# A change to a kernel

A Trainium2 kernel in Tile. Each change is traced through the code before it is run; then its result is given, and at the end why.

## The inputs

From the reference program:

~~~python
D_MODEL = 1024
BATCH = 1
SEQ = 2048
DEPTH = 1
MIX_WIDTH = D_MODEL
SB_WIDTH = D_MODEL // 2
SB_HEADS = 8
SB_HEAD_DIM = SB_WIDTH // SB_HEADS
POOL_WIDTH = MIX_WIDTH - SB_WIDTH
POOL_WINDOWS = (2, 4, 8, 16)
POOL_GROUPS = len(POOL_WINDOWS)
POOL_GROUP_DIM = POOL_WIDTH // POOL_GROUPS
IN_WIDTH = 3 * SB_WIDTH + POOL_WIDTH
D_FF = -(-8 * D_MODEL // (3 * 256)) * 256
Q_BLOCK = 128
N_MOD = 6
EPS = 1e-6
kernel_name = "hybrid_stickbreak_pool_block"
_drawn_inputs = setup_inputs
def setup_inputs(seed: int = 0) -> dict:
    key = jax.random.key(seed)
    ks = jax.random.split(key, 16)
    f32 = jnp.float32
    def nrm(k, shape, fan_in):
        return jax.random.normal(k, shape, f32) * fan_in ** -0.5
    def gain(k):
        return 1.0 + 0.05 * jax.random.normal(k, (DEPTH, D_MODEL), f32)
    return {
        "x": jax.random.normal(ks[0], (BATCH, SEQ, D_MODEL), f32),
        "c": jax.random.normal(ks[1], (BATCH, D_MODEL), f32),
        "w_cond": nrm(ks[2], (DEPTH, D_MODEL, N_MOD * D_MODEL), D_MODEL),
        "b_cond": 0.01 * jax.random.normal(ks[3], (DEPTH, N_MOD * D_MODEL), f32),
        "g_mix_pre": gain(ks[4]),
        "g_mix_post": gain(ks[5]),
        "w_in": nrm(ks[6], (DEPTH, D_MODEL, IN_WIDTH), D_MODEL),
        "w_pool": nrm(ks[7], (DEPTH, POOL_GROUPS, POOL_GROUP_DIM, POOL_GROUP_DIM), POOL_GROUP_DIM),
        "pool_scale": 1.0 + 0.1 * jax.random.normal(ks[8], (DEPTH, POOL_WIDTH), f32),
        "w_out": nrm(ks[9], (DEPTH, MIX_WIDTH, D_MODEL), MIX_WIDTH),
        "g_ffn_pre": gain(ks[10]),
        "g_ffn_post": gain(ks[11]),
        "w_gate": nrm(ks[12], (DEPTH, D_MODEL, D_FF), D_MODEL),
        "w_up": nrm(ks[13], (DEPTH, D_MODEL, D_FF), D_MODEL),
        "w_down": nrm(ks[14], (DEPTH, D_FF, D_MODEL), D_FF),
    }
def setup_inputs(seed=0):
    import zlib
    import numpy as np
    out = dict(_drawn_inputs(seed))
    spreads = {}
    factors = {'b_cond': 3.724}
    for name, (base, spread) in spreads.items():
        noise = np.random.default_rng([zlib.crc32(name.encode()), seed]).standard_normal(out[name].shape)
        drawn = base * np.exp(spread * noise) if base else spread * noise
        out[name] = __import__('jax').numpy.asarray(drawn.astype(out[name].dtype))
    for name, factor in factors.items():
        out[name] = (out[name] * factor).astype(out[name].dtype)
    return out
~~~

## The kernel

This version passes the check below. Parts that the changes do not touch are left out, as marked.

~~~python
import itertools
from contextlib import ExitStack
import concourse.bass as bass
import concourse.tile as tile
from concourse import mybir
from concourse.masks import make_identity
from concourse._compat import with_exitstack
F32 = mybir.dt.float32
F32R = mybir.dt.float32r
AF = mybir.ActivationFunctionType
ALU = mybir.AluOpType
ET = mybir.EngineType
PSUM = bass.MemoryType.PSUM
DRAM = bass.MemoryType.DRAM
P = 128
S = 2048
D = 1024
KC = D // P
HK = KC // 2
# ... lines 20 to 28 left out
EPS = 1e-6
# ... lines 30 to 39 left out
def block_kernel(ctx, tc, x, c, w_cond, b_cond, g_mix_pre, g_mix_post, w_in, w_pool,
                 pool_scale, w_out, g_ffn_pre, g_ffn_post, w_gate, w_up, w_down, out):
# ... lines 42 to 49 left out
    def split(hi, lo, src, low=nc.vector):
        nc.scalar.copy(hi, src)
        low.tensor_tensor(lo, src, raw(hi), ALU.subtract)
    def rows(w):
        return w.rearrange("(kc p) n -> p kc n", p=P)
    def mm3(ps, terms, first=True, last=True):
        n = len(terms)
        for i, ((lh, ll), (rh, rl)) in enumerate(terms):
            nc.tensor.matmul(ps, lh, rh, start=first and i == 0, stop=False)
            nc.tensor.matmul(ps, lh, rl, start=False, stop=False)
            nc.tensor.matmul(ps, ll, rh, start=False, stop=last and i == n - 1)
    def open_pool(stack, name, bufs=1, side=None):
# ... lines 62 to 64 left out
    const = ctx.enter_context(tc.tile_pool(name="const", bufs=1))
# ... lines 66 to 81 left out
    ident = const.tile([P, P], F32, tag="ident", name="ident")
    make_identity(nc, ident)
    mhalf = const.tile([P, 1], F32, tag="mhalf", name="mhalf")
    nc.vector.memset(mhalf, -0.5)
    sumsq = const.tile([P, 2 * KC], F32, tag="sumsq", name="sumsq")
    mods = {n: const.tile([P, KC], F32, tag=n, name=n) for n in ("af", "bf")}
    mods["bm"], mods["am"] = sumsq[:, 0:KC], sumsq[:, KC:]
    def lay_out(pool, tags, pad):
        for tag, bufs, words in tags:
# ... lines 91 to 96 left out
    def rstd_of(pool, ss, name):
        v = pool.tile([P, 1], F32, tag="rs_v", bufs=2, name=f"{name}_v")
        nc.vector.tensor_scalar(v, ss, 1.0 / D, EPS, ALU.mult, ALU.add)
        r = pool.tile([P, 1], F32, tag="rs_r", bufs=4, name=f"{name}_r")
        nc.gpsimd.tensor_tensor(r, v, mhalf, ALU.pow)
        return r
    def modulated_t(pool, new_ps, xs, a, b, name):
        for half in range(2):
            pt = new_ps(f"{name}_pt{half}")
            for j in range(4):
                kc = 4 * half + j
                nc.tensor.transpose(pt[:, j * P:(j + 1) * P], xs[:, kc * P:(kc + 1) * P], ident)
            h32 = ft("tr", f"{name}_h{half}", (P, 4, P)) if pool is fx else pool.tile([P, 4, P], F32, tag="h32", bufs=4, name=f"{name}_h{half}")
            for j in range(4):
                kc = 4 * half + j
                if half:
                    nc.scalar.activation(h32[:, j, :], pt[:, j * P:(j + 1) * P], AF.Identity,
                                         bias=b[:, kc:kc + 1], scale=a[:, kc:kc + 1])
                else:
                    nc.vector.tensor_scalar(h32[:, j, :], pt[:, j * P:(j + 1) * P],
                                            a[:, kc:kc + 1], b[:, kc:kc + 1], ALU.mult, ALU.add)
# ... lines 118 to 131 left out
    def bank_cycle(*tags):
        tags = itertools.cycle(tags)
        return lambda name: psum(next(tags), 1, name)
# ... lines 135 to 139 left out
    zero = c1.tile([P, 1], F32, tag="zero", name="zero")
    nc.vector.memset(zero, 0.0)
# ... lines 142 to 144 left out
    colv = c1.tile([P, 68], F32, tag="colv", name="colv")
# ... lines 146 to 149 left out
    wsp = open_pool(hts, "wsp", bufs=2, side="right")
# ... lines 151 to 154 left out
    tokp = open_pool(pro, "tok", bufs=2, side="right")
    lay_out(tokp, (("ss", 2, 1), ("rs_v", 2, 1), ("rs_r", 4, 1)), 64)
# ... lines 157 to 159 left out
    lows = []
# ... lines 161 to 164 left out
    def cond_step(acc, kc, wc):
        if kc == 0:
            nc.vector.tensor_scalar_mul(acc, wc, cs[:, 0:1])
        else:
            nc.vector.scalar_tensor_tensor(acc, wc, cs[:, kc:kc + 1], acc, ALU.mult, ALU.add)
# ... lines 170 to 173 left out
    def column_part(acc, part, dst):
        ps = t_ps(f"cp{part}")
        for kc in range(KC):
            nc.tensor.matmul(ps[:, kc:kc + 1], acc[:, kc * P:(kc + 1) * P], ones[:, 0:1],
                             start=True, stop=True)
        nc.vector.tensor_tensor(dst, ps[:, 0:KC], colv[:, part * KC:(part + 1) * KC], ALU.add)
    def plus_one_times(dst, g0):
        nc.vector.scalar_tensor_tensor(dst, dst, 1.0, colv[:, g0:g0 + KC], ALU.add, ALU.mult)
    def gate_part(acc, part, g_post, dst):
        hi, lo = (tokp.tile([P, D], F32R, tag=tag, name=f"gs{part}{tag}") for tag in ("xt", "xs"))
# ... lines 184 to 186 left out
        for _ in range(5):
# ... lines 188 to 197 left out
    def bias_load(part):
        gate_bias[part] = b = cond.tile([1, D], F32, tag="brow", bufs=1, name=f"br{part}")
        nc.sync.dma_start(b, b_cond[0:1, part * D:(part + 1) * D])
    def load_ahead():
        while ahead_wc and len(coming_wc) <= 3:
            p, k = ahead_wc.pop(0)
            coming_wc.append(cond_load(p, k, new_wc(f"wc{p}_{k}") if k < 6 else spare[:, k - 6]))
    def cond_sums(part, acc):
        for kc in range(KC):
            load_ahead()
            wc = coming_wc.pop(0)
            if kc < 6:
                cond_step(acc, kc, wc)
            else:
                nc.scalar.mul(wc, wc, cs[:, kc:kc + 1])
                other = wc if kc == 6 else other
                if kc == 7:
                    nc.gpsimd.tensor_tensor(wc, wc, other, ALU.add)
                    last_sum[part] = wc
            if kc == 5 and part in (2, 5):
                nc.vector.tensor_tensor(acc[0:1, :], acc[0:1, :], gate_bias[part], ALU.add)
# ... lines 219 to 221 left out
    def cond_end(part, acc):
        yield
        yield
        nc.vector.tensor_tensor(acc, acc, last_sum.pop(part), ALU.add)
        for _ in range(1 if part in (2, 5) else 6):
            yield
        if part in (2, 5):
            yield from gate_part(acc, part, *((g_mix_post, gmd) if part == 2 else (g_ffn_post, gfd)))
        else:
            column_part(acc, part, mods["bf" if part == 3 else "af"])
            if part == 4:
                plus_one_times(mods["af"], 56)
    def rest_of_cond():
        end = iter(())
        for part in (2, 3, 4, 5):
            acc = new_acc(part)
            for _ in cond_sums(part, acc):
                next(end, None)
                yield
            for _ in end:
                pass
            end = cond_end(part, acc)
        for _ in end:
            yield
    def normed_rows(tb, j, xs=None):
        t0 = tb * TB + j * P
        xt = tokp.tile([P, D], F32, tag="xt", name=f"xt{tb}_{j}")
        ss = tokp.tile([P, 1], F32, tag="ss", name=f"ss{tb}_{j}")
# ... lines 250 to 262 stand in the diff
        if tb == 1:
            both = ht[1][k // HK]
            return both[:, 0, k % HK, cols], both[:, 1, k % HK, cols]
        return ht[tb][0][:, k, cols], ht[tb][1][:, k, cols]
    def new_tokens(tb):
        pool = {0: ha, 2: hb, 3: ha}[tb]
        ht[tb] = (pool.tile([P, KC, TB], F32R, tag="hi", name=f"hth{tb}"),
                  pool.tile([P, KC, TB], F32R, tag="lo", name=f"htl{tb}"))
    def put_tokens(tb, j, xs):
        hi, lo = ht[tb]
        cols = slice(j * P, (j + 1) * P)
        for kcs, h32 in modulated_t(tokp, t_ps, xs, mods["am"], mods["bm"], f"x{tb}_{j}"):
            eng = nc.gpsimd if kcs.start == 0 else nc.vector
            def low(h=hi[:, kcs, cols], l=lo[:, kcs, cols], src=h32, eng=eng):
                nc.scalar.copy(h, src)
                eng.tensor_tensor(l, src, raw(h), ALU.subtract)
            lows.append(low)
            if len(lows) > 1:
                lows.pop(0)()
            yield
        if j == 3:
            lows.pop(0)()
    def token_ops(tb):
        new_tokens(tb)
        xs = normed_rows(tb, 0)
        yield
        for j in range(4):
            nxt = normed_rows(tb, j + 1) if j < 3 else None
            yield from put_tokens(tb, j, xs)
            xs = nxt
    def store_qk(tb, ps, dst, name):
        pool, tag, bufs = (tokp, "e", 2) if tb < 2 else (wst, "e", 1)
# ... lines 295 to 298 left out
        if tb < 2:
            waiting_stores.append([1, store])
        else:
            store()
        stored.add((name[0], int(name[1]), tb))
    def pool_ops(tb, ps, g):
# ... lines 305 to 309 left out
        def take():
            if m is None:
                nc.scalar.copy(u[:, 16:], ps)
            else:
                nc.scalar.mul(u[:, 16:], ps, 1.0 / win)
                nc.scalar.copy(m, ps)
            if tb == 2:
                nc.scalar.mul(u[:, 0:16], halo[g], 1.0 / win)
# ... lines 318 to 322 left out
        while step < win:
            cur = up.tile([P, 16 + TB], F32, tag=f"us{n % 2}", name=f"us{g}_{tb}_{step}")
            yield lambda: (nc.gpsimd if attending else nc.vector).tensor_tensor(cur[:, ahead:], prev[:, ahead:],
                                                  prev[:, ahead - step:16 + TB - step], ALU.add)
            prev, step, ahead, n = cur, 2 * step, ahead + 2 * step, n + 1
        if m is None:
            m = up.tile([P, TB], F32, tag="um", bufs=2, name=f"um{g}_{tb}")
        def mean():
# ... lines 331 to 335 left out
            if tb == 0:
                first = up.tile([P, 16], F32, tag="uf", name=f"uf{g}")
                nc.vector.tensor_tensor(first[:, 0:win], prev[:, 16:16 + win], rcnt[:, 0:win], ALU.mult)
                nc.vector.tensor_tensor(m[:, 0:win], first[:, 0:win], u[:, 16:16 + win], ALU.subtract)
            waiting_stores.append([10, lambda: nc.sync.dma_start(mtd[tb][4 + g], m)])
        yield mean
    small, urgent, waiting_stores = [], [], []
    def run_stores(pieces):
        for entry in list(waiting_stores):
            entry[0] -= pieces
            if entry[0] <= 0:
                waiting_stores.remove(entry)
                entry[1]()
    stored = set()
    attending = False
    def run_small():
        run_stores(1)
        if urgent:
            urgent.pop(0)()
        elif small:
            op = next(small[0], None)
            if op is None:
                small.pop(0)
                run_small()
            else:
                op()
    base = {"q": 0, "k": SBW, "u": 3 * SBW}
    def chunk_load(chunk, th, pair=None):
        kind, m = chunk
        nm = f"w{kind}{m}_{th}"
# ... lines 366 to 373 stand in the diff
    def chunk_lo(c, part, eng=nc.gpsimd):
        ks = slice(2 * part, 2 * part + 2)
        eng.tensor_tensor(c[2][:, ks, :], c[0][:, ks, :], raw(c[1][:, ks, :]), ALU.subtract)
    def chunk_split(c, part, eng=nc.gpsimd):
        chunk_hi(c, part)
        chunk_lo(c, part, eng)
    def pieces(th, chunks, tasks, loaded):
        loaded = dict(enumerate(loaded))
        todo = {}
        for n in {n: 0 for n, _ in tasks if n not in loaded}:
            at = KC * [n for n, _ in tasks].index(n)
            todo.setdefault(at + LOAD_AT[th], []).append((n, None))
            for part in range(4):
                todo.setdefault(at + SPLIT_AT[th][part], []).append((n, part))
        for at in sorted(at for at in todo if at < 0):
            for n, part in todo[at]:
                loaded[n] = chunk_load(chunks[n], th)
        for i, (n, tb) in enumerate(tasks):
            kind, m = chunks[n]
            ps = mm_ps(f"{kind}{m}_{tb}", attending)
            for k in range(KC):
                if k == 0 and th and todo.get(KC * i, [(0, 0)])[0][1] is None:
                    loaded[todo[KC * i][0][0]] = chunk_load(chunks[todo[KC * i][0][0]], th)
                    todo[KC * i].pop(0)
                w = loaded[n]
                mm3(ps, [((w[1][:, k, :], w[2][:, k, :]), tokens(tb, k))],
                    first=k == 0, last=k == KC - 1)
                for c, part in todo.get(KC * i + k, ()):
                    if part is None:
                        loaded[c] = chunk_load(chunks[c], th)
                    else:
                        chunk_split(loaded[c], part)
                if k == KC - 1:
                    take_chunk(chunks[n], tb, ps)
                if not attending:
                    run_small()
                elif urgent:
                    urgent.pop(0)()
# ... lines 412 to 414 left out
    def take_chunk(chunk, tb, ps):
        kind, m = chunk
        if kind == "u":
            ops = pool_ops(tb, ps, m)
            urgent.append(next(ops))
            small.append(ops)
        else:
            urgent.append(lambda: store_qk(tb, ps, (qd if kind == "q" else kd)[m], f"{kind}{m}"))
    def v_pieces(wvs, pool):
        for tb in (1, 0, 2, 3):
            for j in range(4):
# ... lines 426 to 429 left out
                for k in range(KC):
                    mm3(ps, [(tokens(tb, k, cols), (wvs[0][:, k, :], wvs[1][:, k, :]))],
                        first=k == 0, last=k == KC - 1)
                    if k == KC - 1:
                        urgent.append(lambda a=(tb, j, ps, pool): store_v(*a))
                    run_small()
                    yield
    def store_v(tb, j, ps, pool):
        ve = tokp.tile([P, HEADS, 2, DH], F32R, tag="e", bufs=2, name=f"ve{tb}_{j}")
        split(ve[:, :, 0, :], ve[:, :, 1, :], ps.rearrange("p (h d) -> p h d", d=DH))
        nc.sync.dma_start(vd[tb][j * P:(j + 1) * P], raw(ve.rearrange("p h l d -> p h (l d)")))
    def drain_small():
        while small or urgent:
            run_small()
        run_stores(100)
    def weave(main, sides):
        done = [0] * len(sides)
        for n, _ in enumerate(main):
            for i, (ops, first, every) in enumerate(sides):
                if n >= first + done[i] * every:
                    done[i] += 1
                    next(ops, None)
        for ops, _, _ in sides:
            for _ in ops:
                pass
    chunks = [("q", 0), ("k", 0), ("q", 1), ("u", 0), ("k", 1), ("u", 1), ("q", 2), ("u", 2), ("k", 2),
              ("u", 3), ("q", 3), ("k", 3)]
    early = [hb.tile([P, 4, D], F32, tag=tag, name=f"early_{tag}") for tag in ("hi", "lo")]
    for g in range(NG):
        nc.gpsimd.memset(halo[g], 0.0)
    new_tokens(0)
    turned = hc.tile([P, KC, TB], F32, tag="hi", name="turned")
    wcs = hc.tile([P, 4, 2, TB], F32, tag="lo", name="wcs")
    loaded = []
    def row_load(tb, j):
        t0 = tb * TB + j * P
        nc.sync.dma_start(early[tb][:, j, :], xf[t0:t0 + P, :])
        return early[tb][:, j, :]
    halves = [slice(half * TB, (half + 1) * TB) for half in range(2)]
    parts01 = w_cond.rearrange("(p kc) (m n) -> p kc m n", p=P, n=D)
    def piece_load(half, kc):
        piece = wcs[:, kc - HK] if kc >= HK else cond.tile([P, 2, TB], F32, tag="wc", bufs=4, name=f"wc1_{half}_{kc}")
        nc.sync.dma_start(piece, parts01[:, kc, 0:2, halves[half]])
        return piece
# ... lines 474 to 491 stand in the diff
    def turn_rows(j):
        for half in range(2):
            pt = row_ps(f"x0_{j}_pt{half}")
            for k in range(4):
                nc.tensor.transpose(pt[:, k * P:(k + 1) * P], ready[j][:, (4 * half + k) * P:(4 * half + k + 1) * P], ident)
            dst = turned[:, 4 * half:4 * half + 4, j * P:(j + 1) * P]
            src = pt.rearrange("p (k t) -> p k t", t=P)
            if half or j > 1:
                nc.scalar.copy(dst, src)
            else:
                nc.vector.tensor_copy(dst, src)
    def columns(ps, src, first=0):
        for n in range(src.shape[-1] // P):
            nc.tensor.matmul(ps[:, first + n:first + n + 1], src[:, n * P:(n + 1) * P], ones[0:src.shape[0], 0:1], start=True, stop=True)
    def sums_end(half, ps):
        ks = slice(4 * half, 4 * half + 4)
        both, rest = (t.rearrange("p (m k) -> p m k", m=2)[:, :, ks] for t in (sumsq, colv[:, 0:2 * KC]))
        nc.vector.tensor_tensor(both, ps[:, 0:8].rearrange("p (m k) -> p m k", m=2), rest, ALU.add)
        am = mods["am"][:, ks]
# ... lines 511 to 517 stand in the diff
        nc.scalar.activation(hi, src, AF.Identity, bias=b, scale=a)
        if tb:
# ... lines 520 to 529 stand in the diff
            nc.tensor.transpose(pt[:, j * P:(j + 1) * P], early1[j][:, kc * P:(kc + 1) * P], ident)
        return pt
    def turn1(kc, pt=None):
# ... lines 533 to 633 stand in the diff
    for n in range(3):
# ... lines 635 to 643 stand in the diff
        for _ in rest:
            pass
        condst.close()
        pool = open_pool(pro, "wv", bufs=2, side="right")
        wvs.extend((pool, pool.tile([P, KC, SBW], F32R, tag="wvh", bufs=1, name="wvh"),
                    pool.tile([P, KC, SBW], F32R, tag="wvl", bufs=1, name="wvl")))
        for j in range(4):
            cols = slice(j * P, (j + 1) * P)
            w32 = spare[:, j].rearrange("p (k n) -> p k n", k=KC)
            nc.sync.dma_start(w32, rows(w_in)[:, :, 2 * SBW + j * P:2 * SBW + (j + 1) * P])
            yield
            for part in range(4):
                ks = slice(2 * part, 2 * part + 2)
                split(wvs[1][:, ks, cols], wvs[2][:, ks, cols], w32[:, ks, :])
                yield
    weave(pieces(0, chunks, tasks, loaded),
          [(rest, 0, 3.2), (v_weight_ops(), 112, 1.6)])
    drain_small()
    def pool_map_ops():
        pool = wvs[0]
        p32 = spare[:, 0].rearrange("p (k n) -> p k n", k=KC)
        nc.sync.dma_start(p32[:, 0:NG], w_pool.rearrange("g p n -> p g n"))
        yield
        for g in range(NG):
            wp.append([pool.tile([P, P], F32R, tag=f"wp{n}{g}", bufs=1, name=f"wp{n}{g}") for n in "hl"])
            pt = t_ps(f"wpt{g}")
            nc.tensor.transpose(pt[:, 0:P], p32[:, g], ident)
            nc.vector.tensor_scalar_mul(p32[:, g], pt[:, 0:P], colv[:, 64 + g:65 + g])
# ... lines 672 to 674 left out
    def out_weight_ops():
        w32 = hc.tile([P, KC, TB], F32, tag="hi", name="wo32")
        parts = hc.tile([P, 2, 4, TB], F32R, tag="lo", name="wo_parts")
        jobs = [(k, half) for k in (4, 5, 6, 7, 0, 1, 2, 3) for half in range(2)]
        def load(i):
            k, half = jobs[i]
            nc.sync.dma_start(w32[:, i % KC], w_out[k * P:(k + 1) * P, half * TB:(half + 1) * TB])
        def store(i):
            k, half = jobs[i]
            for l in range(2):
                nc.sync.dma_start(wod[k][l][:, half * TB:(half + 1) * TB], raw(parts[:, l, i % 4]))
        for i in range(4):
            load(i)
        for _ in range(6):
            yield
        pss = {}
        for i in range(len(jobs) + 1):
            if i < len(jobs):
                split(parts[:, 0, i % 4], parts[:, 1, i % 4], w32[:, i % KC], (nc.gpsimd, nc.vector)[i % 2])
# ... lines 694 to 698 left out
            if i in pss:
                split(parts[:, 0, (i - 2) % 4], parts[:, 1, (i - 2) % 4], pss[i])
                store(i - 2)
                yield
            if i and jobs[i - 1][0] >= 4:
                pss[i + 1] = av_ps(f"wf{i}")
                mm3(pss[i + 1], [(wp[jobs[i - 1][0] - 4], (parts[:, 0, (i - 1) % 4], parts[:, 1, (i - 1) % 4]))])
                yield
    wp = []
    first_filler = chunk_load(("q", 0), 1)
    def first_filler_ops():
        for part in range(4):
            chunk_split(first_filler, part)
# ... lines 712 to 747 left out
    def weights_step(u, i):
        h, tb, sc = u
# ... lines 750 to 752 left out
        nm = f"{h}_{tb}_{sc}_{i}"
        z = z_ps(f"z{nm}")
# ... lines 755 to 757 left out
        sg = att.tile([P, TB], F32, tag="sg", bufs=5, name=f"sg{nm}")
        nc.scalar.activation(sg[:, 0:L], z[:, 0:L], AF.Sigmoid, scale=0.125)
        pr = att.tile([P, TB + 1], F32, tag="pr", bufs=PRB, name=f"pr{nm}")
        nc.scalar.activation(pr[:, 0:L], z[:, 0:L], AF.Sigmoid, scale=-0.125)
        scans.append((u, i, pr, sg, L, nm))
    def scan_step(u, i, pr, sg, L, nm):
        diag = u[1] == u[2]
        carry = carries.pop(i, None)
        keys = pr[:, 0:L][:, ::-1]
        if diag:
            nc.gpsimd.memset(pr[:, L:L + 1], 0.0)
            nc.vector.tensor_tensor_scan(keys, keys, begin[:, TB - L:][:, ::-1], zero, ALU.mult, ALU.add)
# ... lines 770 to 772 left out
        if u[2]:
            carries[i] = att.tile([P, 1], F32, tag=f"carry{i}", bufs=2, name=f"carry{nm}")
            nc.gpsimd.tensor_copy(carries[i], pr[:, 0:1])
        w = att.tile([P, TB], F32, tag="w", bufs=OFF + 4, name=f"w{nm}")
        nc.gpsimd.tensor_tensor(w[:, 0:L], sg[:, 0:L], pr[:, 1:L + 1], ALU.mult)
        wss.setdefault(u, []).append(w)
    def turn_step(u, b):
        h, tb, sc = u
        i0 = b if sc == tb else 0
        lo0 = i0 * P
        nm = f"{h}_{tb}_{sc}_{b}"
        wt = t_ps(f"wt{nm}")
        for i in range(i0, 4):
            nc.tensor.transpose(wt[:, i * P:(i + 1) * P], wss[u][i][:, b * P:(b + 1) * P], ident)
        wh = att.tile([P, TB], F32R, tag="wth", bufs=4, name=f"wth{nm}")
        wl = att.tile([P, TB], F32R, tag="wtl", bufs=4, name=f"wtl{nm}")
        split(wh[:, lo0:], wl[:, lo0:], wt[:, lo0:])
        return wh, wl, lo0
    def values_step(u, b, wh, wl, lo0):
        h, tb, sc = u
        hp, j = h // 2, h % 2
        first = sc == tb and b == 0
        last = sc == 0 and b == 3
        if first:
# ... lines 797 to 799 left out
        nc.tensor.matmul(av[:, lo0:], vb, wh[:, lo0:], start=first, stop=False)
        nc.tensor.matmul(av[:, lo0:], vb, wl[:, lo0:], start=False, stop=last)
        if last:
            end = (h, tb) == (HEADS - 1, NTB - 1)
            o1 = (up if end else wsp).tile([P, TB], F32, tag="um" if end else "o1", bufs=2 if end else 1, name=f"o1_{h}_{tb}")
# ... lines 805 to 808 left out
        h, tb, sc = u
# ... lines 810 to 812 left out
    chunks = []
    for hp in range(4):
        chunks += [("q", hp), ("k", hp)]
        chunks += [("u", g) for g in {1: (0,), 3: (1, 2, 3)}.get(hp, ())]
    def fillers():
        yield from pieces(1, chunks, tasks, [first_filler])
        while urgent:
            urgent.pop(0)()
    tasks = [(n, tb) for n in range(len(chunks) - 2) for tb in (2, 3)]
    tasks += [(n, tb) for tb in (2, 3) for n in (len(chunks) - 2, len(chunks) - 1)]
    fill = fillers()
    N_PIECES = 9 * 2 * len(chunks) + 1
# ... lines 825 to 832 left out
    for _ in range(START // 2):
        next(fill)
# ... lines 835 to 837 left out
    nc.vector.tensor_copy(begin[:, TB - P:], ident)
# ... lines 839 to 848 left out
    def mix_load(T):
        tb, cols = T // 4, slice((T % 4) * P, (T % 4 + 1) * P)
        m32 = (wst if T in SEQUENCE[:2] else op0).tile([P, KC, P], F32, tag="w32", name=f"m32_{T}")
        nc.sync.dma_start(m32, mtd[tb][:, :, cols].rearrange("k p t -> p k t"))
        if T in SEQUENCE[:2]:
# ... lines 854 to 856 left out
            l32 = l32s.pop(0)
        else:
            l32 = wsp.tile([P, HK, P], F32, tag="o1", bufs=1, name=f"l32_{T}")
        nc.sync.dma_start(l32, mld[tb][:, :, cols].rearrange("k p t -> p k t"))
        return T, m32, l32
    def mix_add(T, m32, l32):
        nc.gpsimd.tensor_tensor(m32[:, 0:HK], m32[:, 0:HK], l32, ALU.add)
        return T, m32
    def mix_split(T, m32):
        mh = wsp.tile([P, KC, P], F32R, tag="wh", name=f"mh_{T}")
        ml = wsp.tile([P, KC, P], F32R, tag="wl", name=f"ml_{T}")
        for half in range(2):
            ks = slice(4 * half, 4 * half + 4)
            split(mh[:, ks], ml[:, ks], m32[:, ks])
        return T, mh, ml
    def mix_products(T, mh, ml):
        pss = []
        for nh in range(2):
            cs2 = slice(nh * TB, (nh + 1) * TB)
            pss.append(f_ps(f"mix{T}_{nh}"))
            for k in range(KC):
                mm3(pss[nh], [((mh[:, k, :], ml[:, k, :]), (wo[k][0][:, cs2], wo[k][1][:, cs2]))],
                    first=k == 0, last=k == KC - 1)
# ... lines 880 to 886 left out
    def mix_pieces(count):
        while products and count:
            if next(products[0], 0) == 0:
                products.pop(0)
# ... lines 891 to 894 left out
    for n in range(len(steps) + OFF):
        late_values = len(waiting) > LAG and waiting[0][0][1] == waiting[0][0][2] and waiting[0][1] == 0
        if len(waiting) > LAG and not late_values:
            values_step(*waiting.pop(0))
# ... lines 899 to 904 left out
        if len(scans) > 1 or n >= len(steps) and scans:
            scan_step(*scans.pop(0))
        if n >= OFF:
            u, b = steps[n - OFF]
            waiting.append((u, b, *turn_step(u, b)))
        if late_values:
            values_step(*waiting.pop(0))
        goal = min(START, START // 2 + n) + (N_PIECES - START) * spent / (4 * sum(area[:END]))
        while fill is not None and taken < goal:
            taken += 1
            if next(fill, 0) == 0:
                fill = None
        if small and (n > len(steps) if fill is None and len(small) == 1 else n % POOL_EVERY == 0):
            run_small()
        for pool, here in ((hb, not wo and taken >= HB_FREE), (ha, len(wo) == 4 and fill is None)):
# ... lines 920 to 925 left out
        if n in FIRST_LOADS:
            firsts.append(mix_load(SEQUENCE[FIRST_LOADS.index(n)]))
        if n in FIRST_SPLITS:
            products.append(mix_products(*mix_split(*firsts.pop(0))))
# ... lines 930 to 945 left out
    def operand(name):
        used[0] += 1
        pool = fx if fx is not None and used[0] % (RB + 1) == 0 else ring
        return [pool.tile([P, TB], F32R, tag=f"w{n}", bufs=1 if pool is fx else RB, name=f"{name}_{n}") for n in "hl"]
# ... lines 950 to 954 left out
    def put(ops, n, cols, src, low=nc.vector):
        split(ops[n][0][:, :, cols], ops[n][1][:, :, cols], src, low)
# ... lines 957 to 963 left out
    def after_mix(T):
        pss = mixed.pop(T)
        xt = op.tile([P, D], F32, tag="xt", name=f"xr{T}")
        nc.sync.dma_start(xt, xf[T * P:(T + 1) * P, :])
        ss = op.tile([P, 2], F32, tag="ss", name=f"mss{T}")
        x1 = op.tile([P, D], F32, tag="x1", name=f"x1_{T}")
        halves = [slice(nh * TB, (nh + 1) * TB) for nh in range(2)]
        for nh in range(2):
            nc.scalar.activation(x1[:, halves[nh]], pss[nh], AF.Square, accum_out=ss[:, nh:nh + 1])
        nc.vector.tensor_tensor(ss[:, 0:1], ss[:, 0:1], ss[:, 1:2], ALU.add)
        r = rstd_of(op, ss[:, 0:1], f"mr{T}")
        for nh in range(2):
            nc.vector.scalar_tensor_tensor(x1[:, halves[nh]], pss[nh], r, gm[:, halves[nh]], ALU.mult, ALU.mult)
            if T != SEQUENCE[-1]:
                nc.gpsimd.tensor_tensor(x1[:, halves[nh]], x1[:, halves[nh]], xt[:, halves[nh]], ALU.add)
        if T != SEQUENCE[-1]:
            nc.sync.dma_start(x1d[T], x1)
        return xt, x1
    def ffn_rows(T, xt, x1):
        if T == SEQUENCE[-1]:
            nc.vector.tensor_tensor(x1, x1, xt, ALU.add)
            nc.sync.dma_start(x1d[T], x1)
        s2 = op.tile([P, 1], F32, tag="s2", name=f"s2_{T}")
        nc.scalar.activation(xt, x1, AF.Square, accum_out=s2)
        r2 = rstd_of(op, s2, f"fr{T}")
        if T != SEQUENCE[-1]:
            nc.vector.tensor_scalar_mul(xt, x1, r2)
            return xt
        xs = ft("gf", f"x1s{T}", (P, D))
        nc.vector.tensor_scalar_mul(xs[:, 0:TB], x1[:, 0:TB], r2)
        nc.scalar.mul(xs[:, TB:], x1[:, TB:], r2)
        return xs
    held_rows = {}
    def put_h2(T, xs, pool=None):
        i, second = T % NTS % HK, T % NTS >= HK
        cols = slice(i * P, (i + 1) * P)
        for kcs, h32 in modulated_t(pool or op, f_ps, xs, mods["af"], mods["bf"], f"f{T}"):
# ... lines 1001 to 1010 left out
            else:
# ... lines 1012 to 1014 left out
                nc.vector.tensor_tensor(t2, t3, t2, ALU.add)
# ... lines 1016 to 1023 left out
    def quarters(w32):
        return [w32[i][:, k:k + HK, :].rearrange("p k n -> p (k n)") for i in (0, 1) for k in (0, HK)]
    def matrix(kind, src, sb, j, take):
# ... lines 1027 to 1029 left out
        def load():
            if kind == "g":
                w32 = ring.tile([P, 2, KC, P], F32, tag="w32", bufs=1, name=f"{name}_32")
                w32 = [w32[:, i] for i in range(2)]
            else:
                w32 = [ft(f"w32{i}", f"{name}_32{i}", (P, KC, P)) for i in range(2)]
            for i, f in enumerate((j, j + HF)):
                (nc.scalar if turn_back else nc.sync).dma_start(w32[i], rows(src)[:, :, f * P:(f + 1) * P])
            st["a11"], st["a12"], st["s1"], st["a22"] = quarters(w32)
# ... lines 1039 to 1041 left out
        def s1():
            nc.gpsimd.tensor_tensor(st["s1"], st["s1"], st["a22"], ALU.add)
# ... lines 1044 to 1049 left out
        def plus(tag, ps, rest):
            t = ft("tr" if turn_back else tag, f"{tag}{name}")
            nc.vector.tensor_tensor(t, ps, rest, ALU.add)
# ... lines 1053 to 1063 left out
        def step(w, t, after):
# ... lines 1065 to 1068 left out
            def mm():
                st["ps"] = ps = f_ps(f"{t}_{name}")
                (wh, wl), (th, tl) = st[w + "r"], ops[t]
                mm3(ps, [((wh[:, k, :], wl[:, k, :]), (th[:, k, :], tl[:, k, :])) for k in range(HK)])
# ... lines 1073 to 1087 left out
    def gate_up(sb, j):
        ss = {}
        def take_gate(i, tb, ps, rest):
            s = ss[i, tb] = ft("s", f"s{sb}_{j}_{i}{tb}")
            nc.vector.tensor_tensor(s, ps, rest, ALU.add)
# ... lines 1093 to 1095 left out
        def take_up(i, tb, ps, rest):
            s = ss[i, tb]
            u = ft("cu", f"cu{sb}_{j}_{i}{tb}")
            nc.vector.tensor_tensor(u, ps, rest, ALU.add)
# ... lines 1100 to 1103 left out
            a11, a12, a22 = ss[0, 0], ss[1, 0], ss[1, 1]
            s3, s2, s4 = (ft("gs", f"g{n}{sb}_{j}") for n in ("s3", "s2", "s4"))
            def sums():
                for n, t, x, y, op in (("s3", s3, a11, s, ALU.subtract), ("s1", s, s, a22, ALU.add),
# ... lines 1108 to 1111 left out
            if j == HF - 1:
                slow.append(sums())
# ... lines 1114 to 1118 left out
        if sb == 0 and j > 0:
            for i, at in [(j - 1, {HF - 2: 7, HF - 1: 1}.get(j, 10))] + [(j, 9)] * (j == HF - 1):
                for n, op in zip((8, 5, 4, 2, 0), down_sums(i)):
                    r[at].ahead.append((n, op))
        return r
    def combine(eng, b11, b12, b21, b22):
        for n, t, x, y, op in (("t3", b12, b22, b12, ALU.subtract), ("t2", b11, b12, b11, ALU.add),
# ... lines 1126 to 1128 left out
    def down_sums(j):
        st = []
        def load():
            for i, n0 in ((j, 0), (j, TB), (j + HF, 0), (j + HF, TB)):
                st.append(ft("tr", f"wd{i}_{n0}"))
                nc.sync.dma_start(st[-1], w_down[i * P:(i + 1) * P, n0:n0 + TB])
            st.append(combine(nc.gpsimd, *st))
        def one():
            n, t = next(st[4])
            nc.sync.dma_start(td[n][:, j, :], t)
        return [load] + [one] * 4
    def raw_tokens(tags, sb, i):
        r = []
        for n, tag in enumerate(tags):
# ... lines 1143 to 1145 left out
            r.append(t)
        return r
    def late_operands():
# ... lines 1149 to 1151 left out
        def load():
            if len(raw) < len(todo):
# ... lines 1154 to 1156 left out
                raw.append(t)
        def puts():
# ... lines 1159 to 1164 left out
            put_h2(*late.pop(0), fx)
            yield
        for _ in slots:
# ... lines 1168 to 1184 left out
    def down(sb, dn):
# ... lines 1186 to 1189 left out
        def start():
            st["gf"] = gf = ft("gf", f"gf{sb}", (P, D))
            nc.sync.dma_start(gf, gfd)
            st["ss"] = sumsq.rearrange("p (r h) -> p r h", h=2)
            for n in ("v", "u"):
                st[n] = [ft(slots.pop(0), f"y{sb}_{n}{i}") for i in range(HK)]
        def add_block(ps, i, j, g, w):
            cols = slice(i * P, (i + 1) * P)
            mm3(ps, [((g[0][:, cols], g[1][:, cols]), w)], first=j == 0, last=j == HF - 1)
        def phase(n, a, b, parts, held=0):
            if b[0] == "b":
                src = wd_rows[b[1] == "2"][:, :, (b[2] == "2") * TB:][:, :, 0:TB]
            else:
                src = td[b]
            ph = {}
            QF = 3 if n == "p1" else 4
            def chunk(j):
                name = f"{sb}{n}_{j}"
                def load_g():
                    m = min(QF, HF - held - j)
                    quads.append(j)
                    if len(quads) % 2:
                        t = ring.tile([P, 4, TB], F32, tag="w32", bufs=1, name=f"g{name}")
                        t = [t[:, 0:2], t[:, 2:4]]
                    else:
                        t = [ft(f"w32{i}", f"g{name}{i}", (P, 2, TB)) for i in range(2)]
# ... lines 1216 to 1218 left out
                def load_w():
                    ph["w", j] = t = ft("tr", f"w{name}")
                    nc.sync.dma_start(t, src[:, j, :])
                def split_gw():
                    pairs = []
                    for kind, s in (("g", ph["gq", j // QF][j % QF // 2][:, j % QF % 2, :]), ("w", ph["w", j])):
                        pair = operand(f"{kind}{name}")
                        split(*pair, s)
                        pairs.append(pair)
# ... lines 1228 to 1230 left out
                        ph["ps"] = [f_ps(f"dn{sb}{n}_{i}") for i in range(HK)]
# ... lines 1232 to 1234 left out
                if j % QF == 0:
                    s.ahead.append((5, load_g))
                s.ahead.append((5, load_w))
                if j == HF - 1:
                    s.take = [(1 + m + (i if n == "p3" and m < 2 else 2 * i), lambda i=i, f=f: f(i, ph["ps"][i]))
                              for i in range(HK) for m, f in enumerate(parts)]
                return s
            def held_load():
                for kind, rows_of in (("g", ga[sb][a]), ("w", src)):
                    ph[kind] = t = dn().tile([P, held, TB], F32, tag=f"{kind}k", bufs=1, name=f"{kind}k{sb}{n}")
                    nc.sync.dma_start(t, rows_of[:, HF - held:, :])
            def held_chunk(j):
                def split_gw():
                    ph[j] = [[dn().tile([P, TB], F32R, tag=f"{kind}k{l}", bufs=held, name=f"{kind}{sb}{n}_{j}{l}") for l in "hl"]
                             for kind in "gw"]
                    for kind, pair in zip("gw", ph[j]):
                        split(*pair, ph[kind][:, j - HF + held, :])
                s = Step(0, lambda: None, lambda: None)
                m = j - HF + held
                s.ahead.append((HELD_AT[1] + j - 2 * m, split_gw))
                if m == 0:
                    s.ahead.append((HELD_AT[0] + j, held_load))
                return s
            r = [held_chunk(j) if j >= HF - held else chunk(j) for j in range(HF)]
            if held:
                def tail(i):
# ... lines 1261 to 1263 left out
                    total, weigh, bank, other = parts
# ... lines 1265 to 1271 left out
        def add(t, ps, rest):
            nc.vector.tensor_tensor(t, ps, rest, ALU.add)
        def square(t, row, half, junk):
            nc.scalar.activation(junk, t, AF.Square, scale=D ** -0.5, accum_out=st["ss"][:, row, half:half + 1])
# ... lines 1276 to 1291 left out
            nc.vector.scalar_tensor_tensor(r, r, EPS, st["ss"][:, row, 1:2], ALU.add, ALU.add)
            nc.gpsimd.tensor_tensor(r, r, mhalf, ALU.pow)
        def store(row, half, src, queue):
            T = sb * NTS + row
            queue.dma_start(of[T * P:(T + 1) * P, half * TB:(half + 1) * TB], src)
        def last_finish(row, half, t, src, cut, queue=nc.sync):
# ... lines 1298 to 1304 left out
        def finish(row, c):
            r = st["ss"][:, row, 0:1]
            T = sb * NTS + row
# ... lines 1308 to 1379 left out
        for n, a, b, parts in (
                ("p1", "a11", "b11", [p1]),
                ("p2", "a12", "b21", [p2, lambda i, ps: first_half_done(i, ps)]),
                ("p6", "s2", "t2", [p6]),
                ("p7", "s3", "t3", [p7]),
                ("p5", "s1", "t1", [p6, p5, p5_done]),
# ... lines 1386 to 1392 left out
    def halves():
# ... lines 1394 to 1399 left out
        def last():
# ... lines 1401 to 1466 left out
        s.ps = s.mm()
# ... lines 1468 to 1488 left out
def kernel(**inputs):
# ... lines 1490 to 1494 left out
    for name in _INS:
        a = _np.ascontiguousarray(inputs[name])
        arrays[f"in_{name}_dram"] = a
        args.append(nc.dram_tensor(f"in_{name}_dram", a.shape, mybir.dt.from_np(a.dtype), kind="ExternalInput").ap())
# ... lines 1499 to 1503 left out
~~~

## The check

Each version is built for the chip and then run in the instruction-level simulator with its race detector on. The run must end, and the outputs must be finite and agree with the reference within bounds. A version can fail by a data race, a semaphore race, a deadlock, NaN or inf, wrong values, a read of memory that it has not written, or a refusal by the build. The simulator fills memory that was never written with NaN and refuses most reads of bytes that still belong to an earlier tile. Tile gives a tile its slot at its first write; tiles of one tag take their slots in the order in which the code first writes them, while other ready work may be reordered; a deadlock over slots is found when the kernel is built.

## Change 1, to the kernel above

~~~diff
--- before.py
+++ after.py
@@ -250,13 +250,14 @@
         if xs is None:
             xs = tokp.tile([P, D], F32, tag="xs", name=f"xs{tb}_{j}")
             nc.sync.dma_start(xt, xf[t0:t0 + P, :])
-            nc.scalar.activation(xs, xt, AF.Square, accum_out=ss)
+            nc.scalar.activation(xs, xt, AF.Square, scale=1.0 / 32, accum_out=ss)
         else:
-            nc.scalar.activation(xt, xs, AF.Square, accum_out=ss)
+            nc.scalar.activation(xt, xs, AF.Square, scale=1.0 / 32, accum_out=ss)
             xt = xs
-        r = rstd_of(tokp, ss, f"x{tb}_{j}")
+        r = tokp.tile([P, 1], F32, tag="rs_r", bufs=4, name=f"x{tb}_{j}_r")
+        nc.gpsimd.scalar_tensor_tensor(r, ss, EPS, mhalf, ALU.add, ALU.pow)
         if tb == 1:
-            return lambda: nc.scalar.mul(xs, xt, r) if j % 2 else nc.vector.tensor_scalar_mul(xs, xt, r)
+            return lambda: nc.vector.tensor_scalar_mul(xs, xt, r)
         nc.vector.tensor_scalar_mul(xs, xt, r)
         return xs
     def tokens(tb, k, cols=slice(0, TB)):
@@ -366,8 +367,9 @@
         w32 = wst.tile([P, KC, P], F32, tag="w32", name=f"{nm}_32")
         n0 = base[kind] + m * P
         nc.sync.dma_start(w32, rows(w_in)[:, :, n0:n0 + P])
-        return (w32, *(pair or (wsp.tile([P, KC, P], F32R, tag="wh", name=f"{nm}_h"),
-                                wsp.tile([P, KC, P], F32R, tag="wl", name=f"{nm}_l"))))
+        return (w32, *(new_pair(nm) if pair is None else pair))
+    def new_pair(nm):
+        return [wsp.tile([P, KC, P], F32R, tag=f"w{n}", name=f"{nm}_{n}") for n in "hl"]
     def chunk_hi(c, part):
         ks = slice(2 * part, 2 * part + 2)
         nc.scalar.copy(c[1][:, ks, :], c[0][:, ks, :])
@@ -474,18 +476,20 @@
     ready = [row_load(0, j) for j in range(4)]
     c_sb = cond.tile([P, KC], F32, tag="c", bufs=1, name="c_sb")
     nc.scalar.dma_start(c_sb, c[0].rearrange("(p kc) -> p kc", p=P))
+    nc.scalar.activation(sumsq[:, 0:1], zero, AF.Sigmoid)
+    coming = [piece_load(0, kc) for kc in range(4)]
     vrows = cond.tile([P, P], F32, tag="vrows", bufs=1, name="vrows")
-    nc.scalar.dma_start(vrows[0:48, :], b_cond[0].rearrange("(r q) -> r q", q=P))
-    nc.scalar.dma_start(vrows[48:56, :], g_mix_pre[0].rearrange("(r q) -> r q", q=P))
-    nc.scalar.dma_start(vrows[56:64, :], g_ffn_pre[0].rearrange("(r q) -> r q", q=P))
-    nc.scalar.dma_start(vrows[64:68, :], pool_scale[0].rearrange("(r q) -> r q", q=P))
-    coming = [piece_load(0, kc) for kc in range(KC)]
+    nc.sync.dma_start(vrows[0:48, :], b_cond[0].rearrange("(r q) -> r q", q=P))
+    nc.sync.dma_start(vrows[48:56, :], g_mix_pre[0].rearrange("(r q) -> r q", q=P))
+    nc.sync.dma_start(vrows[56:64, :], g_ffn_pre[0].rearrange("(r q) -> r q", q=P))
+    nc.sync.dma_start(vrows[64:68, :], pool_scale[0].rearrange("(r q) -> r q", q=P))
+    coming += [piece_load(0, kc) for kc in range(4, KC)]
     acc = new_acc(0)
     row = cond.tile([1, TB], F32, tag="brow", bufs=1, name="am_row")
     normed_rows(0, 0, ready[0])
-    normed_rows(0, 1, ready[1])
     nc.scalar.activation(cs, c_sb, AF.Sigmoid)
     nc.vector.tensor_tensor(cs, cs, c_sb, ALU.mult)
+    normed_rows(0, 1, ready[1])
     normed_rows(0, 2, ready[2])
     normed_rows(0, 3, ready[3])
     row_ps = bank_cycle("w0", "w1", "a0", "a1", "z1", "z2")
@@ -511,7 +515,7 @@
         nc.vector.scalar_tensor_tensor(am, am, 1.0, colv[:, 48 + 4 * half:52 + 4 * half], ALU.add, ALU.mult)
     def late_sum(kc):
         cond_step(acc, kc, late_pieces[kc].rearrange("p m n -> p (m n)"))
-    def modulate(tb, kc, src):
+    def modulate(tb, kc, src, lows=()):
         hi, lo = tokens(tb, kc)
         a, b = mods["am"][:, kc:kc + 1], mods["bm"][:, kc:kc + 1]
         h32 = tokp.tile([P, TB], F32, tag="h32", bufs=4, name=f"h{tb}_{kc}")
@@ -520,10 +524,12 @@
             nc.scalar.activation(h32, src, AF.Identity, bias=b, scale=a)
         else:
             nc.vector.tensor_scalar(h32, src, a, b, ALU.mult, ALU.add)
+        for low in lows:
+            low()
         nc.vector.tensor_tensor(lo, h32, raw(hi), ALU.subtract)
-    def modulate0(*ks):
+    def modulate0(*ks, lows=()):
         for kc in ks:
-            modulate(0, kc, turned[:, kc, :])
+            modulate(0, kc, turned[:, kc, :], lows)
     def turned1(kc):
         pt = t_ps(f"x1_{kc}")
         for j in range(4):
@@ -533,101 +539,113 @@
         modulate(1, kc, pt or turned1(kc))
     first_ps = {}
     first_banks = {(0, 0): mm_only, (0, 1): av_ps, (1, 1): av_ps}
-    def first_products(n, tb, *ks):
+    def first_products(n, tb, *ks, parts=(range(3),)):
         if (n, tb) not in first_ps:
             first_ps[n, tb] = first_banks.get((n, tb), z_ps)(f"first{n}_{tb}")
         ps = first_ps[n, tb]
-        if ks == (0, 1):
-            for part in range(3):
-                for k in ks:
-                    nc.tensor.matmul(ps, loaded[n][1 + part % 2][:, k, :], tokens(tb, k)[part // 2], start=k == part == 0, stop=False)
-        else:
+        for some in parts:
             for k in ks:
-                mm3(ps, [((loaded[n][1][:, k, :], loaded[n][2][:, k, :]), tokens(tb, k))], first=k == 0, last=k == KC - 1)
+                for p in some:
+                    nc.tensor.matmul(ps, loaded[n][1 + p // 2][:, k, :], tokens(tb, k)[p % 2], start=k == p == 0, stop=(k, p) == (KC - 1, 2))
         if ks[-1] == KC - 1:
             take_chunk(chunks[n], tb, ps)
     for j in range(4):
         turn_rows(j)
     tv = t_ps("tv")
-    nc.tensor.transpose(tv[:, 0:68], vrows[0:68, :], ident[0:68, 0:68])
-    nc.vector.tensor_copy(colv, tv[:, 0:68])
     sums = z_ps("am")
     for kc in range(KC):
         cond_step(acc[:, 0:TB], kc, coming[kc][:, 0])
         nc.tensor.matmul(sums[0:1, :], cs[:, kc:kc + 1], coming[kc][:, 1], start=not kc, stop=kc == KC - 1)
+        if kc == 5:
+            nc.tensor.transpose(tv[:, 0:68], vrows[0:68, :], ident[0:68, 0:68])
+            nc.vector.tensor_copy(colv, tv[:, 0:68])
     nc.scalar.copy(row, sums[0:1, :])
     loaded += [chunk_load(chunks[n], 0) for n in range(2)]
     early1 = [row_load(1, j) for j in range(4)]
-    late_pieces = [piece_load(1, kc) for kc in range(4)]
     loaded.append(chunk_load(chunks[2], 0, [tokp.tile([P, KC, P], F32R, tag="xs", name=f"third{n}") for n in "hl"]))
-    late_pieces += [piece_load(1, kc) for kc in range(4, KC)]
+    late_pieces = [piece_load(1, kc) for kc in range(KC)]
     ht[1] = [hb.tile([P, 2, HK, TB], F32R, tag="hi", name="ht1a")]
     ps0 = t_ps("am_columns0")
     columns(ps0, acc[:, 0:TB])
     columns(ps0, row, HK)
-    for part in range(4):
-        chunk_split(loaded[0], part, nc.vector)
+    chunk_hi(loaded[0], 0)
+    chunk_lo(loaded[0], 0, nc.vector)
+    chunk_hi(loaded[0], 1)
+    chunk_hi(loaded[1], 0)
     sums_end(0, ps0)
-    modulate0(0, 1)
-    first_products(0, 0, 0, 1)
+    modulate0(0, lows=[lambda: chunk_lo(loaded[0], 1, nc.vector)])
+    modulate0(1, lows=[lambda: chunk_lo(loaded[1], 0, nc.vector)])
+    modulate0(2, 3)
+    first_products(0, 0, 0, 1, parts=((0, 2), (1,)))
+    first_products(1, 0, 0, 1, parts=((0, 2), (1,)))
     scales = [normed_rows(1, 0, early1[0]), normed_rows(1, 1, early1[1])]
-    chunk_split(loaded[1], 0, nc.vector)
-    modulate0(2, 3)
     chunk_split(loaded[1], 1, nc.vector)
-    scales += [normed_rows(1, 2, early1[2]), normed_rows(1, 3, early1[3])]
-    first_products(1, 0, 0, 1)
     first_products(0, 0, 2, 3)
-    for scale in scales:
-        scale()
-    late_sum(0)
-    late_sum(1)
+    scales.pop(0)()
     first_products(1, 0, 2, 3)
+    scales += [normed_rows(1, 2, early1[2])]
     chunk_split(loaded[2], 0, nc.vector)
     chunk_split(loaded[2], 1, nc.vector)
+    scales += [normed_rows(1, 3, early1[3])]
+    for scale in scales[:2]:
+        scale()
+    first_products(2, 0, 0, 1, 2, 3)
+    late_sum(0)
+    scales[2]()
+    for part in (2, 3):
+        chunk_hi(loaded[0], part)
+        chunk_hi(loaded[1], part)
     turn1(0)
     turn1(1)
-    first_products(2, 0, 0, 1)
+    late_sum(1)
+    for n in range(3):
+        first_products(n, 1, 0)
+    turn1(2)
     late_sum(2)
-    turn1(2)
+    for n in range(3):
+        first_products(n, 1, 1)
     turn1(3)
-    first_products(2, 0, 2, 3)
+    for part in (2, 3):
+        chunk_hi(loaded[2], part)
+    pt4 = turned1(HK)
+    for n in range(3):
+        first_products(n, 1, 2)
     for kc in range(3, KC):
         late_sum(kc)
-    for ks in ((0, 1), (2, 3)):
-        for n in range(2):
-            first_products(n, 1, *ks)
-    first_products(2, 1, 0, 1)
-    for part in (2, 3):
-        chunk_hi(loaded[1], part)
-        chunk_hi(loaded[2], part)
+    for n in range(2):
+        first_products(n, 1, 3)
     ps1 = t_ps("am_columns1")
-    pt4 = turned1(HK)
     columns(ps1, acc)
+    for n in range(3):
+        chunk_lo(loaded[n], 2, nc.vector)
+    chunk_lo(loaded[0], 3, nc.vector)
     sums_end(1, ps1)
-    first_products(2, 1, 2, 3)
-    modulate0(4, 5)
-    chunk_lo(loaded[1], 2, nc.vector)
-    chunk_lo(loaded[2], 2, nc.vector)
+    first_products(2, 1, 3)
+    modulate0(4, lows=[lambda: chunk_lo(loaded[1], 3, nc.vector)])
+    modulate0(5, lows=[lambda: chunk_lo(loaded[2], 3, nc.vector)])
     modulate0(6, 7)
-    chunk_lo(loaded[1], 3, nc.vector)
-    chunk_lo(loaded[2], 3, nc.vector)
+    loaded.append(chunk_load(chunks[3], 0, [tokp.tile([P, KC, P], F32R, tag="xt", name=f"fourth{n}") for n in "hl"]))
+    loaded.append(chunk_load(chunks[4], 0, ()))
     load_ahead()
-    loaded.append(chunk_load(chunks[3], 0, [tokp.tile([P, KC, P], F32R, tag="xt", name=f"fourth{n}") for n in "hl"]))
     ht[1].append(hc.tile([P, 2, HK, TB], F32R, tag="lo", name="ht1b"))
     turn1(4, pt4)
-    first_products(0, 0, 4, 5)
-    first_products(1, 0, 4, 5)
+    for n in range(3):
+        first_products(n, 0, 4, parts=((0, 2),))
+    for n in range(3):
+        first_products(n, 0, 4, parts=((1,),))
     turn1(5)
-    first_products(2, 0, 4, 5)
+    for n in range(3):
+        first_products(n, 0, 5)
     turn1(6)
     first_products(0, 0, 6, 7)
+    run_small()
+    turn1(7)
     first_products(1, 0, 6, 7)
-    turn1(7)
-    chunk_split(loaded[3], 0)
     run_small()
-    chunk_split(loaded[3], 1)
+    chunk_split(loaded[3], 0, nc.vector)
+    first_products(2, 0, 6, 7)
+    chunk_split(loaded[3], 1, nc.vector)
     run_small()
-    first_products(2, 0, 6, 7)
     spare = hc.tile([P, 4, D], F32, tag="hi", name="spare")
     bias_load(2)
     rest = rest_of_cond()
@@ -635,9 +653,15 @@
         for ks in ((4, 5), (6, 7)):
             first_products(n, 1, *ks)
             if not n:
-                chunk_split(loaded[3], 2 + ks[0] // 6)
+                chunk_split(loaded[3], 2 + ks[0] // 6, nc.vector)
+            if n == 1:
+                if ks[0] == 4:
+                    loaded[4] = (loaded[4][0], *new_pair("wk1_0"))
+                chunk_split(loaded[4], ks[0] // 6, nc.vector)
+            if n == 2:
+                chunk_split(loaded[4], 2 + ks[0] // 6, nc.vector)
+            next(rest)
             run_small()
-            next(rest)
     tasks = [(n, tb) for n in range(3, len(chunks)) for tb in range(2)]
     wvs = []
     def v_weight_ops():
~~~

### Trace

1. The hunks, in order.
- `normed_rows`: both Squares gain `scale=1.0 / 32`. `rstd_of` gives way to one `nc.gpsimd.scalar_tensor_tensor` into a tag `rs_r` tile. The tb 1 scaling moves to VectorE.
- `chunk_load` and `new_pair`: `pair is None` replaces `pair or`; tags `wh`, `wl` of `wsp` (bufs=2).
- Prologue: a dummy Sigmoid into `sumsq[:, 0:1]`; `vrows` loads move to the sync queue; `wc` and `wcs` loads split 4 + 4; the `cs` ops move up.
- `modulate` and `modulate0` gain `lows`.
- `first_products` gains `parts`, with new operand indices and start/stop flags.
- The `tv` transpose into `colv` moves into the `kc` loop.
- The hi/lo splits of chunks 0 to 2, the `late_sum` calls and the turns are reordered.
- Chunk 4 is loaded with an empty pair into tag `w32` of `wst`.
- Last loop: chunk 4 gets its pair and splits; `next(rest)` moves before `run_small()`.

2. Norm arithmetic. An activation computes func(scale·in + bias), so the Square yields x²/1024 and `ss` holds the mean over D = 1024. The new line computes (ss + EPS) pow `mhalf`, with `mhalf` = -0.5. `rstd_of` computed (ss/1024 + EPS)^-0.5, so the values agree.

3. Is the new GpSimd instruction legal? `r`, `ss` and `mhalf` are [128, 1] fp32 SBUF tiles starting at partition 0, so neither the PSUM rule nor the start-partition rule is touched. The form of the instruction is what is new.
- Every printed `scalar_tensor_tensor` of the passing code is on `nc.vector`, with `add` and `mult` only.
- Every printed `ALU.pow` is a two-input `nc.gpsimd.tensor_tensor`.
- The same formula is split over two engines twice: in `rstd_of`, and in the down stage as `nc.vector.scalar_tensor_tensor(r, r, EPS, ...)` followed by `nc.gpsimd.tensor_tensor(r, r, mhalf, ALU.pow)`.
- The Trainium skill, GPSIMD Engine Reference, names `tensor_tensor`, `tensor_reduce`, `iota`, `memset`, `tensor_copy` and DMAs for this engine, and describes each opcode as needing its own Q7 kernel entry. Whether a fused scalar-tensor-tensor with `pow` has one, the Trainium skill does not say.

This engine, opcode and ALU combination appears nowhere else in the printed kernel. It is first traced at `normed_rows(0, 0, ready[0])`, and the suspicion stays open.

4. Slots of `rs_r` (bufs=4) and `ss` (2). For tb 0, each `r` is read at once. For tb 1, r0 and r1 are written, `scales.pop(0)()` reads r0, r2 and r3 are written, `scales[:2]` reads r1 and r2, and `scales[2]()` reads r3. At most three are live in four slots. Each `ss` is freed by the GpSimd read alone. The lambdas bind `xs`, `xt`, `r` per call. All four rows are scaled before `turn1(0)` transposes `early1`.

5. Dummy Sigmoid. It reads `zero`, written by `nc.vector.memset(zero, 0.0)`, and puts 0.5 into column 0 of `mods["bm"]`. `sums_end(0, ps0)` overwrites columns 0:4 and 8:12 of `sumsq` from `ps` and `colv` before `modulate0(0)` reads them, and Tile orders the two writes.

6. `tv` and `colv`. At kc = 5 the transpose falls inside the open group of `sums`. `tv` comes from `t_ps` and `sums` from `z_ps`; both tiles are live, so they hold different banks and the group's written-bits survive. `colv` is first read in `sums_end(0, ps0)`, after the loop. `cs` is written before the first `cond_step`.

7. Operand indices. p = 0 gives weight `[1]` (hi) with token 0 (hi), p = 1 gives hi × lo, and p = 2 gives `[2]` (lo) × hi: the three terms of `mm3`. With `parts=((0, 2), (1,))` and ks (0, 1), the order is (0,0), (0,2), (1,0), (1,2), (0,1), (1,1). `start=k == p == 0` is true for the first only.

8. Coverage of k per group.
- (0,0) and (1,0): 0,1; 2,3; 4 in two calls (p 0 and 2, then p 1); 5; 6,7.
- (2,0): 0 to 3; 4; 5; 6,7.
- (n,1): 0, 1, 2 and 3 (n = 2 after `sums_end(1, ps1)`), then 4,5 and 6,7.

Each term appears once, and `stop` falls on (7, 2), the last matmul. `take_chunk` fires once per group. Six banks hold groups, while `pt4` and `ps1` come from `t_ps`, two live tiles as before. `turned1(HK)` follows `turn1(3)`, whose readers need only the first half of `am`. The definition of `t_ps` is left out.

9. Writers before readers for the weights. A part covers k = 2·part and 2·part + 1.
- Chunk 0: hi0, lo0, hi1, then lo1 inside `modulate0(0)`. Hi2 and hi3 come in the `(2, 3)` loop, lo2 and lo3 before `sums_end(1, ps1)`.
- Chunk 1: hi0, lo0 in `modulate0(1)`, part 1 by `chunk_split` before `first_products(1, 0, 2, 3)`, hi2 and hi3, lo2, then lo3 in `modulate0(4)`.
- Chunk 2: parts 0 and 1 before `first_products(2, 0, 0, 1, 2, 3)`, hi2 and hi3 after `turn1(3)`, lo2, then lo3 in `modulate0(5)`.

Every lo follows its hi, and every part precedes its first matmul. Each `lows` call passes a single kc, so each low runs once.

10. `late_sum`. kc 0, 1, 2, then 3 to 7 all precede `columns(ps1, acc)`. `late_sum(0)` overwrites `acc` after `columns(ps0, acc[:, 0:TB])` has read it. Pieces 0 to 3 use four `wc` slots. `wcs` is last read by `late_sum(7)`, before `ht1b` takes tag `lo`.

11. Slots of `w32`. Chunks 0, 1 and 2 were already live together, since parts 2 and 3 of chunk 1 were split after chunk 2's parts 0 and 1. Now all three stay live until their lo3, so three slots are needed where two sufficed: chunk 0 used to be fully split before chunk 2's first read. With two slots, chunk 2's load would depend on lo3 of chunk 0, which stands behind `chunk_split(loaded[2], 0, nc.vector)` in the code, and that is a cycle risk. The `bufs` of `wst` is in lines left out. Chunks 3 and 4 load after all three lo3 writes.

12. Chunk 4's pair. `()` is not None, so `loaded[4]` is `(w32,)` until n = 1, ks (4, 5). There `new_pair` takes the `wh` and `wl` slots of chunk 0, whose last matmul was issued at n = 0, ks (6, 7). Parts run 4//6 = 0, 6//6 = 1, then 2 and 3 at n = 2. `pieces` finds index 4 in `loaded` and schedules no load for it. Chunk 5's pair reuses chunk 1's slot, which is free by then. The `fourth` tiles under tag `xt` follow the tb 1 Square scratch writes.

13. Weighing. The arithmetic, the accumulation flags and the write-before-read order all close on printed lines. Two points remain open. The first is the fused add-and-`pow` on GpSimd from step 3. If it is unsupported, it is met at the first `normed_rows` call of the build on every schedule, ahead of any slot scheduling. The second is the third live `w32` tile from step 11, which depends on an unprinted buffer count and would show later as a slot deadlock. The engine split of this formula elsewhere in the kernel points to the first, though no stated rule settles it. The forecast is a refusal by the build, with a pass as the next likeliest outcome.

Verdict before the run: the build refuses it (chance of passing: 36 in 100).

### Result

The version was refused by the build.

~~~text
ValueError: I-297: Engine Pool is invalid for TensorScalarPtr instruction. Must be DVE. A scalar_tensor_tensor runs only on the Vector engine (DVE), and the compiler refuses the program. Use nc.vector.scalar_tensor_tensor
  line 1525, in kernel: block_kernel(tc, *args, o)
  line 489, in block_kernel: normed_rows(0, 0, ready[0])
  line 258, in normed_rows: nc.gpsimd.scalar_tensor_tensor(r, ss, EPS, mhalf, ALU.add, ALU.pow)
~~~

## Trying a fix

Step 3 found this fault. Error I-297 at line 258 names its fused GpSimd add-and-`pow`, reached from line 489, `normed_rows(0, 0, ready[0])`. The repair puts a VectorE add before the two-input GpSimd `pow`; no other printed `scalar_tensor_tensor` is on GpSimd.

~~~diff
--- before.py
+++ after.py
@@ -256,5 +256,6 @@
             xt = xs
         r = tokp.tile([P, 1], F32, tag="rs_r", bufs=4, name=f"x{tb}_{j}_r")
-        nc.gpsimd.scalar_tensor_tensor(r, ss, EPS, mhalf, ALU.add, ALU.pow)
+        nc.vector.tensor_scalar(r, ss, 1.0, EPS, ALU.mult, ALU.add)
+        nc.gpsimd.tensor_tensor(r, r, mhalf, ALU.pow)
         if tb == 1:
             return lambda: nc.vector.tensor_scalar_mul(xs, xt, r)
~~~

Both instruction forms stand in `rstd_of`, and the in-place `pow` stands in the down stage. The value is still (mean + EPS)^-0.5, with the scaled Square kept. `r` keeps its four `rs_r` slots, and `ss` is released by the VectorE read. The remaining risk is the third live `w32` tile of step 11, whose buffer count is not printed and which this refusal could have hidden. A pass is more likely. Chance of passing: 82 in 100.

The patched version deadlocked.

~~~text
DeadlockException: Deadlock detected!
Tile wq1_0_32_406 (needed by I-407, InstDMACopy from kernel.py::370) is waiting for a slot of tag 'w32' of pool 'wst' (bufs=2); all of that tag's slots are held by wk0_0_32_396, wq0_0_32_392.
Tile wc2_0_660 (needed by I-661, InstDMACopy from kernel.py::163) is waiting for a slot of tag 'wc' of pool 'cond' (bufs=4); all of that tag's slots are held by wc1_1_0_408, wc1_1_1_410, wc1_1_2_412, wc1_1_3_414.
Tile spare_751 (needed by I-801, InstDMACopy from kernel.py::163) is waiting for a slot of tag 'hi' of pool 'hc' (bufs=1); all of that tag's slots are held by turned_265.
Tile br5_840 (needed by I-841, InstDMACopy from kernel.py::200) is waiting for a slot of tag 'brow' of pool 'cond' (bufs=1); all of that tag's slots are held by br2_752.
If the tiles on a line above must be live at the same time, raise bufs= for their tag or give some of them another tag.
[cut]
~~~

### A second try, on top of the first

The I-297 refusal is gone; it hid the slot fault of step 11. Chunk 2's tile `wq1_0_32_406` waits in I-407 for a `w32` slot of `wst`, bufs=2, held by chunks 0 and 1 (`wq0_0_32_392`, `wk0_0_32_396`). Chunk 0's slot is freed only after its parts 2 and 3 are read. The change moved those hi and lo steps behind `chunk_split(loaded[2], 0, nc.vector)` and the matmuls that need chunk 2, so the load stands before its own release. The messages for `wc`, `spare` and `br5` likely follow, being later loads; the rest is cut. The repair must finish chunk 0 before chunk 2's first read, as the passing kernel did. The buffer count of `wst` is unprinted, so the order is mended.

~~~diff
--- before.py
+++ after.py
@@ -586,4 +586,6 @@
     first_products(1, 0, 2, 3)
     scales += [normed_rows(1, 2, early1[2])]
+    chunk_split(loaded[0], 2, nc.vector)
+    chunk_split(loaded[0], 3, nc.vector)
     chunk_split(loaded[2], 0, nc.vector)
     chunk_split(loaded[2], 1, nc.vector)
@@ -595,5 +597,4 @@
     scales[2]()
     for part in (2, 3):
-        chunk_hi(loaded[0], part)
         chunk_hi(loaded[1], part)
     turn1(0)
@@ -618,7 +619,6 @@
     ps1 = t_ps("am_columns1")
     columns(ps1, acc)
-    for n in range(3):
+    for n in range(1, 3):
         chunk_lo(loaded[n], 2, nc.vector)
-    chunk_lo(loaded[0], 3, nc.vector)
     sums_end(1, ps1)
     first_products(2, 1, 3)
~~~

Chunk 0 is now read to its end before anything needs chunk 2, so two `w32` slots serve chunks 1 and 2. Chunks 3 and 4 follow after the lo3 steps in `modulate0(4)` and `modulate0(5)`, and are first read later. Each part is still split once, before its matmuls. The risk left is a further cycle in the reordered prologue, over PSUM banks or the `wc` and `brow` tiles that the cut message lists. Chance of passing: 83 in 100.

The patched version passed the check.

The run confirms the new chunk 0 order: the deadlock is gone, and the patch cures both faults for the check; it was not run on a chip. It gives up the later splits of chunk 0's parts 2 and 3 and the `EPS` add on GpSimd. The second try calls the buffer count "unprinted", but the deadlock message prints `bufs=2`. Whether moving fewer of the chunk 0 steps suffices is untested. The second try also says that the repair "must finish chunk 0 before chunk 2's first read"; that is one way, for the deadlock message also offers a larger `bufs=` or another tag, and neither was tried.

## Why change 1 failed

The first rule comes from the build's message: a `scalar_tensor_tensor` runs only on the Vector engine. The message objects to the engine and says nothing against `ALU.pow` or the operands. Before the change, `rstd_of` kept to two instructions that build: a multiply and add by `tensor_scalar` on VectorE and a two-input power on GpSimd.

The refusal hid a second fault, with a rule of its own. Tile gives a tile its slot at its first write, and a slot that is taken becomes free only after the last use of the tile in it. A load must therefore not wait for reads that depend on the load's own first reader or, where an engine is held to the written order, that the code places behind that first reader on the same engine. With two slots under tag `w32`, the passing kernel kept this rule by splitting all four parts of chunk 0 before the first part of chunk 2.

On a chip. The build refuses this version, so no program exists and nothing reaches a chip.

The trace in hindsight. Step 3 decided the refusal, and step 13 ranked it first. Step 3 rested on a pattern in the printed code, and it blamed the combination of engine, opcode and `pow`; the message settles that the pairing of engine and instruction is enough.

Step 11 found the second fault too, and its dependence of chunk 2's load on lo3 of chunk 0 holds. It rested on the left-out `bufs` of `wst`, which the deadlock message then gave as two. Step 13 left both doubts open and named a pass as the next likeliest outcome; both were real, so with the first cured the version deadlocked.

One sentence of step 11 is false: it opens by saying that chunks 0, 1 and 2 were already live together, but its reason covers only chunks 1 and 2, and the step itself then notes that chunk 0 used to be fully split before chunk 2's first read. Step 8 left the definition of `t_ps` open; the patched version passed with those banks as the change uses them.

To carry over. When a change fuses two steps into one instruction or moves an instruction to another engine, check that the engine accepts that instruction before tracing its data; here `scalar_tensor_tensor` builds only on `nc.vector`. When it delays the last read of a tile, count the slots of the tag: a later load must not wait for a read that depends on that load's own first reader or, where an engine is held to the written order, that the code places behind that first reader on the same engine.
